# Last layer of the down projection: where the final column group's second token block is accumulated, squared and scaled in PSUM

A Trainium2 kernel in raw Bass, reviewed for correctness before it was run.

## The reference

~~~python
import math
import jax
import jax.numpy as jnp
from jax import lax
import numpy as np
D_MODEL = 2048
BATCH = 1
SEQ = 256
DEPTH = 2
CHUNK = 64
Q_BLOCK = 128
N_MEM = 256
MAX_OFFSET = 4096
H_A = 4
DK_A = 64
DV_A = 2 * DK_A
H_B = 6
D_B = 128
FORGET_BIAS_CENTRE = 2.0
H_C = 6
Q_LORA = 512
KV_LORA = 256
D_NOPE = 64
D_ROPE = 32
DV_C = 128
ROPE_THETA = 10000.0
D_MIX = H_A * DV_A + H_B * D_B + H_C * DV_C
SPLIT_SIZES = (H_A * 2 * DK_A, H_A * 2 * DK_A, H_A * DV_A,
               H_B * D_B, H_B * D_B, H_B * D_B, H_B,
               Q_LORA, KV_LORA, D_ROPE)
D_IN = 2 * H_A * 2 * DK_A + H_A * DV_A + 3 * H_B * D_B + H_B + Q_LORA + KV_LORA + D_ROPE
N_BUCKETS = 32
MAX_DISTANCE = 512
H_X = 4
D_X = 128
D_FF = 4096
CONV_W = 3
EPS = 1e-6
NEG_INF = -1e30
kernel_name = "hymba_style_diff_fox_mla_streaming_trunk"
def _split_points():
    pts, acc = [], 0
    for s in SPLIT_SIZES[:-1]:
        acc += s
        pts.append(acc)
    return pts
def rms(x):
    xf = x.astype(jnp.float32)
    return (xf * lax.rsqrt(jnp.mean(xf * xf, axis=-1, keepdims=True) + EPS)).astype(x.dtype)
def rmsnorm(x, g):
    return rms(x) * g.astype(x.dtype)
def rope_angles(positions, dtype):
    inv = ROPE_THETA ** (-jnp.arange(0, D_ROPE, 2, dtype=jnp.float32) / D_ROPE)
    ang = positions.astype(jnp.float32)[..., None] * inv
    return jnp.cos(ang).astype(dtype), jnp.sin(ang).astype(dtype)
def apply_rope(t, cos, sin):
    t1, t2 = t[..., :D_ROPE // 2], t[..., D_ROPE // 2:]
    return jnp.concatenate([t1 * cos - t2 * sin, t2 * cos + t1 * sin], axis=-1)
def t5_bucket(rel):
    half = N_BUCKETS // 2
    max_exact = half // 2
    ret = jnp.where(rel > 0, half, 0)
    n = jnp.abs(rel)
    nf = jnp.maximum(n, 1).astype(jnp.float32)
    large = max_exact + (jnp.log(nf / max_exact) / math.log(MAX_DISTANCE / max_exact)
                         * (half - max_exact)).astype(jnp.int32)
    large = jnp.minimum(large, half - 1)
    return ret + jnp.where(n < max_exact, n, large)
def to_blocks(t):
    b, s = t.shape[0], t.shape[1]
    t = t.reshape((b, s // Q_BLOCK, Q_BLOCK) + t.shape[2:])
    return jnp.moveaxis(t, 1, 0)
def from_blocks(t):
    t = jnp.moveaxis(t, 0, 1)
    return t.reshape((t.shape[0], t.shape[1] * t.shape[2]) + t.shape[3:])
def hybrid_mixer(h, positions, rel_bias, w_in, b_forget, lam, lam_init,
                 q_norm, kv_norm, w_uq, w_ukv, head_norm, w_out):
    B, S, _ = h.shape
    f32 = jnp.float32
    qa, ka, va, qb, kb, vb, fb, cq, ckv, kr = jnp.split(h @ w_in, _split_points(), axis=-1)
    qa = qa.reshape(B, S, H_A, 2, DK_A)
    ka = ka.reshape(B, S, H_A, 2, DK_A)
    va = va.reshape(B, S, H_A, DV_A)
    lam = lam.astype(f32)
    lam_val = jnp.exp(jnp.sum(lam[0] * lam[1])) - jnp.exp(jnp.sum(lam[2] * lam[3])) + lam_init
    qb = qb.reshape(B, S, H_B, D_B)
    kb = kb.reshape(B, S, H_B, D_B)
    vb = vb.reshape(B, S, H_B, D_B)
    log_f = jax.nn.log_sigmoid(fb.astype(f32) + b_forget.astype(f32))
    cum_f = jnp.cumsum(log_f, axis=1)
    cum_f_k = jnp.transpose(cum_f, (0, 2, 1))
    cq = rmsnorm(cq, q_norm)
    ckv = rmsnorm(ckv, kv_norm)
    qc = (cq @ w_uq).reshape(B, S, H_C, D_NOPE + D_ROPE)
    kvc = (ckv @ w_ukv).reshape(B, S, H_C, D_NOPE + DV_C)
    qn, qr = qc[..., :D_NOPE], qc[..., D_NOPE:]
    kn, vc = kvc[..., :D_NOPE], kvc[..., D_NOPE:]
    cos, sin = rope_angles(positions, h.dtype)
    qr = apply_rope(qr, cos[:, :, None], sin[:, :, None])
    kr = apply_rope(kr, cos, sin)
    k_idx = jnp.arange(S)
    def attend_block(args):
        blk, qa_b, qb_b, fq_b, qn_b, qr_b, pq_b = args
        q_idx = blk * Q_BLOCK + jnp.arange(Q_BLOCK)
        chunk_ok = (k_idx[None, :] // CHUNK) <= (q_idx[:, None] // CHUNK)
        frame_ok = k_idx[None, :] <= q_idx[:, None]
        bucket = t5_bucket(positions[:, None, :] - pq_b[:, :, None])
        bias = jnp.moveaxis(rel_bias[bucket], -1, 1)[:, :, None].astype(f32)
        s_a = jnp.einsum('bqhmd,bkhmd->bhmqk', qa_b, ka).astype(f32) * DK_A ** -0.5 + bias
        p_a = jax.nn.softmax(jnp.where(chunk_ok, s_a, NEG_INF), axis=-1)
        p_a = p_a[:, :, 0] - lam_val * p_a[:, :, 1]
        o_a = jnp.einsum('bhqk,bkhd->bqhd', p_a.astype(va.dtype), va)
        s_b = (jnp.einsum('bqhd,bkhd->bhqk', qb_b, kb).astype(f32) * D_B ** -0.5
               + jnp.transpose(fq_b, (0, 2, 1))[..., None] - cum_f_k[:, :, None, :])
        p_b = jax.nn.softmax(jnp.where(frame_ok, s_b, NEG_INF), axis=-1)
        o_b = jnp.einsum('bhqk,bkhd->bqhd', p_b.astype(vb.dtype), vb)
        s_c = (jnp.einsum('bqhd,bkhd->bhqk', qn_b, kn)
               + jnp.einsum('bqhr,bkr->bhqk', qr_b, kr)).astype(f32) * (D_NOPE + D_ROPE) ** -0.5
        p_c = jax.nn.softmax(jnp.where(chunk_ok, s_c, NEG_INF), axis=-1)
        o_c = jnp.einsum('bhqk,bkhd->bqhd', p_c.astype(vc.dtype), vc)
        return o_a, o_b, o_c
    n_blk = S // Q_BLOCK
    o_a, o_b, o_c = lax.map(attend_block, (jnp.arange(n_blk), to_blocks(qa), to_blocks(qb),
                                           to_blocks(cum_f), to_blocks(qn), to_blocks(qr),
                                           to_blocks(positions)))
    o_a = rms(from_blocks(o_a)) * (1.0 - lam_init)
    o_b = rms(from_blocks(o_b))
    o_c = rms(from_blocks(o_c))
    o = jnp.concatenate([o_a.reshape(B, S, -1), o_b.reshape(B, S, -1), o_c.reshape(B, S, -1)],
                        axis=-1) * head_norm.astype(h.dtype)
    return o @ w_out
def memory_xattn(h, mem_n, wq, wkv, wo):
    B, S, _ = h.shape
    q = (h @ wq).reshape(B, S, H_X, D_X)
    k, v = jnp.split(mem_n @ wkv, 2, axis=-1)
    k = k.reshape(B, N_MEM, H_X, D_X)
    v = v.reshape(B, N_MEM, H_X, D_X)
    s = jnp.einsum('bqhd,bkhd->bhqk', q, k).astype(jnp.float32) * D_X ** -0.5
    p = jax.nn.softmax(s, axis=-1)
    o = jnp.einsum('bhqk,bkhd->bqhd', p.astype(v.dtype), v).reshape(B, S, H_X * D_X)
    return o @ wo
def conv_ffn(h, w_up, conv_w, conv_b, w_down):
    S = h.shape[1]
    u = h @ w_up
    up = jnp.pad(u, ((0, 0), (CONV_W - 1, 0), (0, 0)))
    c = conv_b.astype(h.dtype)
    for tap in range(CONV_W):
        c = c + up[:, tap:tap + S] * conv_w[tap]
    gate, val = jnp.split(c, 2, axis=-1)
    return (jax.nn.gelu(gate, approximate=True) * val) @ w_down
def setup_inputs(seed: int = 0) -> dict:
    key = jax.random.key(seed)
    ks = jax.random.split(key, 22)
    f32 = jnp.float32
    def nrm(k, shape, scale):
        return jax.random.normal(k, shape, f32) * scale
    def gain(k, shape):
        return 1.0 + 0.05 * jax.random.normal(k, shape, f32)
    x = nrm(ks[0], (BATCH, SEQ, D_MODEL), 1.0)
    mem = nrm(ks[1], (BATCH, N_MEM, D_MODEL), 1.0)
    offset = jax.random.randint(ks[2], (BATCH, 1), 0, MAX_OFFSET, dtype=jnp.int32)
    positions = offset + jnp.arange(SEQ, dtype=jnp.int32)[None, :]
    rel_bias = nrm(ks[3], (N_BUCKETS, H_A), 0.5)
    w_in = nrm(ks[4], (DEPTH, D_MODEL, D_IN), D_MODEL ** -0.5)
    b_forget = FORGET_BIAS_CENTRE + 0.5 * jax.random.normal(ks[5], (DEPTH, H_B), f32)
    lam = nrm(ks[6], (DEPTH, 4, DK_A), 0.1)
    q_norm = gain(ks[7], (DEPTH, Q_LORA))
    kv_norm = gain(ks[8], (DEPTH, KV_LORA))
    w_uq = nrm(ks[9], (DEPTH, Q_LORA, H_C * (D_NOPE + D_ROPE)), Q_LORA ** -0.5)
    w_ukv = nrm(ks[10], (DEPTH, KV_LORA, H_C * (D_NOPE + DV_C)), KV_LORA ** -0.5)
    head_norm = gain(ks[11], (DEPTH, D_MIX))
    w_out = nrm(ks[12], (DEPTH, D_MIX, D_MODEL), D_MIX ** -0.5)
    norm_gains = gain(ks[13], (DEPTH, 6, D_MODEL))
    mem_norm = gain(ks[14], (DEPTH, D_MODEL))
    wq_x = nrm(ks[15], (DEPTH, D_MODEL, H_X * D_X), D_MODEL ** -0.5)
    wkv_x = nrm(ks[16], (DEPTH, D_MODEL, 2 * H_X * D_X), D_MODEL ** -0.5)
    wo_x = nrm(ks[17], (DEPTH, H_X * D_X, D_MODEL), (H_X * D_X) ** -0.5)
    w_up = nrm(ks[18], (DEPTH, D_MODEL, 2 * D_FF), D_MODEL ** -0.5)
    conv_w = nrm(ks[19], (DEPTH, CONV_W, 2 * D_FF), CONV_W ** -0.5)
    conv_b = nrm(ks[20], (DEPTH, 2 * D_FF), 0.02)
    w_down = nrm(ks[21], (DEPTH, D_FF, D_MODEL), D_FF ** -0.5)
    return {"x": x, "mem": mem, "positions": positions, "rel_bias": rel_bias,
            "w_in": w_in, "b_forget": b_forget, "lam": lam, "q_norm": q_norm,
            "kv_norm": kv_norm, "w_uq": w_uq, "w_ukv": w_ukv, "head_norm": head_norm,
            "w_out": w_out, "norm_gains": norm_gains, "mem_norm": mem_norm,
            "wq_x": wq_x, "wkv_x": wkv_x, "wo_x": wo_x, "w_up": w_up,
            "conv_w": conv_w, "conv_b": conv_b, "w_down": w_down}
def reference(x, mem, positions, rel_bias, w_in, b_forget, lam, q_norm, kv_norm, w_uq, w_ukv,
              head_norm, w_out, norm_gains, mem_norm, wq_x, wkv_x, wo_x, w_up, conv_w, conv_b,
              w_down):
    for i in range(DEPTH):
        g = norm_gains[i]
        lam_init = 0.8 - 0.6 * math.exp(-0.3 * i)
        h = rmsnorm(x, g[0])
        y = hybrid_mixer(h, positions, rel_bias, w_in[i], b_forget[i], lam[i], lam_init,
                         q_norm[i], kv_norm[i], w_uq[i], w_ukv[i], head_norm[i], w_out[i])
        x = x + rmsnorm(y, g[1])
        mem_n = rmsnorm(mem, mem_norm[i])
        h = rmsnorm(x, g[2])
        x = x + rmsnorm(memory_xattn(h, mem_n, wq_x[i], wkv_x[i], wo_x[i]), g[3])
        h = rmsnorm(x, g[4])
        x = x + rmsnorm(conv_ffn(h, w_up[i], conv_w[i], conv_b[i], w_down[i]), g[5])
    return x
_drawn_inputs = setup_inputs
def setup_inputs(seed=0):
    import zlib
    import numpy as np
    out = dict(_drawn_inputs(seed))
    spreads = {}
    factors = {'conv_b': 2.82}
    for name, (base, spread) in spreads.items():
        noise = np.random.default_rng([zlib.crc32(name.encode()), seed]).standard_normal(out[name].shape)
        drawn = base * np.exp(spread * noise) if base else spread * noise
        out[name] = jnp.asarray(drawn.astype(out[name].dtype))
    for name, factor in factors.items():
        out[name] = (out[name] * factor).astype(out[name].dtype)
    return out
~~~

## The kernel before

This version failed with a data race:

~~~text
PsumBankConflict: PSUM bank conflict (core 0): Activation READ(ps) and the earlier PE WRITE(ps) both use PSUM bank 3, partitions 0-31, and nothing orders them: the earlier instruction is PE instruction #10430 and engine Activation is only synchronized with PE instructions through #10412. Two engines may not access one 2048-byte PSUM bank within the same 32-partition quadrant at the same time, reads included and whether or not their bytes overlap (here partitions 0-127 on PE and 0-127 on Activation): the bank is one single-ported RAM per partition and the hardware does not arbitrate. On trn2 the NEFF runs to completion and NRT reports TRAINIUM_NC_ERROR_TYPE_PSUM_COLLISION (NRT_EXEC_COMPLETED_WITH_ERR, code 1004), a colliding read can return corrupted data and a colliding Activation or DVE write is mostly dropped; measured for every pairing of a PE write, an Activation read or write and a DVE read or write in one block, clean across quadrants and across banks. Order the two with a semaphore wait, or put them on different banks. (neuron-cc's scheduler fences such pairs, in a pass concourse does not run; Tile serializes the accesses to each PSUM bank.)
Prior Instruction I-9735 :  PE Matmult out=[dt.float32@ps_set+1792:[[4096, 128], [1, 256]]] in=[dt.float32r@w_hi_50_set+3840:[[4096, 128], [1, 256]], dt.float32r@act_t_96_set+16256:[[16384, 128], [1, 128]]] start_tensor_calc=False stop_tensor_calc=True tile_size=(128, 128) tile_position=(0, 0)  update:S[split_free]++1
[cut]
~~~

Parts that the change does not touch are left out, as marked.

~~~python
from contextlib import ExitStack
import numpy as np
import concourse.bass as bass
from concourse import mybir
F32 = mybir.dt.float32
F32R = mybir.dt.float32r
BF16 = mybir.dt.bfloat16
I32 = mybir.dt.int32
ALU = mybir.AluOpType
ACT = mybir.ActivationFunctionType
AX = mybir.AxisListType.X
P = 128
D, SEQ, DEPTH = 2048, 256, 2
TB = SEQ // P
KC = D // P
H_A, DK_A, H_B, D_B, H_C = 4, 64, 6, 128, 6
Q_LORA, KV_LORA, D_NOPE, D_ROPE = 512, 256, 64, 32
D_FF, H_X, D_X, CHUNK = 4096, 4, 128, 64
DQ_C = D_NOPE + D_ROPE
EPS, NEG = 1e-6, -1e30
HEADS = H_A + H_B + H_C
HR = D_ROPE // 2
C_QA, C_KA, C_VA, C_QB, C_KB, C_VB = 0, 512, 1024, 1536, 2304, 3072
C_F, C_CQ, C_CKV = 3840, 3846, 4358
PW = 1024
RAW = 8
SPL = 4
W_IN_GROUPS = [
# ... lines 29 to 37 left out
N_IN = sum(g[2] for g in W_IN_GROUPS)
P_OUT = N_IN
P_MEMK = P_OUT + 32
P_WQ = P_MEMK + 8
P_MEMV = P_WQ + 8
P_WO = P_MEMV + 8
P_UP = P_WO + 8
UPG = 16
P_DOWN = P_UP + 8 * UPG
NPIECES = P_DOWN + 64
SEVEN = [0, 2, 4, 6, 8, 10]
PASS_HEAD, PASS_TAIL = [1, 3], [[14, 15], [12, 14, 15]]
PASS_MID = [[5, 0, 7, 2, 9, 4, 11, 6, 13, 8, 12, 10], [0, 5, 2, 7, 4, 9, 6, 11, 8, 13, 10]]
COMBS = UPG // 2 - 1
DOWN_RAW, DOWN_SPLITS, DOWN_FREED = [], [], []
# ... lines 53 to 73 left out
NSPLITS = P_DOWN + len(DOWN_SPLITS)
assert len(DOWN_RAW) == 64 and NSPLITS % SPL == 0
SEVEN_AT = [P_DOWN + i for i, s in enumerate(DOWN_SPLITS) if s[0] == "A"]
LAST_SEVEN = [P_DOWN + max(i for i, s in enumerate(DOWN_SPLITS) if s[0] == "C" and s[1] == q) for q in range(2)]
# ... lines 78 to 80 left out
G_OUT = len(W_IN_GROUPS)
G_MEMK, G_WQ, G_MEMV, G_WO, G_DOWN, NGROUPS = G_OUT + 4, G_OUT + 6, G_OUT + 8, G_OUT + 9, G_OUT + 13, G_OUT + 17
HEAD_ORDER = [10, 11, 12, 13, 14, 15, 4, 5, 6, 7, 8, 9, 0, 1, 2, 3]
OUT_HEAD = 6
OUT_ORDER = ([(0, j) for j in range(OUT_HEAD)] + [(1, j) for j in range(OUT_HEAD)]
# ... lines 86 to 88 left out
NCOL = CCONV + 16 * UPG
RBF, RINIT = 0, H_B
NROW = RINIT + 2
NEAR = [1, 2, 3, 4, 5, 6, 7, 8, 14, 23, 39, 64, 108, 182, 305]
EDGES = [-t + 1 for t in NEAR] + NEAR
EDGE_ROWS = 32
NEVER = -3.0e38
C_INV, C_EDGE, C_PLUS, C_MINUS, C_SEL, C_H1 = 0, D_ROPE // 2, D_ROPE // 2 + 1, D_ROPE // 2 + 5, D_ROPE // 2 + 9, D_ROPE // 2 + 25
C_FSGN = C_H1 + DEPTH * KC
C_FSUB, C_FLO, C_FA, C_FONE, C_FNEG, C_FPOS = [C_FSGN + 1 + i for i in range(5)] + [C_FSGN + 6 + H_B]
NCONST = C_FPOS + H_B
BIAS_ROUNDS = [(0, i, 4, P) for i in range(2)] + [(1, i, 2, SEQ) for i in range(4)]
RSQRT_BITS = float(0x5f3759df)
SQ_DB = float(np.float32(np.sqrt(D_B)))
HEAD_SEQ = [("C", h) for h in range(H_C)] + [("B", h) for h in range(H_B)] + [("A", h) for h in range(H_A)]
def jobs_of(n):
    return [(n, m) for m in range(2 if HEAD_SEQ[n][0] == "A" else 1)]
JOB = {}
# ... lines 107 to 109 left out
BATCHES = {H_A + H_B: (HEADS, H_C - 1), H_A: (H_A + H_B, H_C + H_B - 1), 0: (H_A, HEADS - 1)}
BUSY_START, BUSY_WO, BUSY_LAYER = 11, 20, 13
OUT_BLOCKS = ((0, 3), (3, 5), (5, 7), (7, 8))
POOLED = (3, 4)
FFN_TURN = [
# ... lines 115 to 129 left out
LAYER_TURN = [
# ... lines 131 to 248 left out
LAYER_STEPS = [layer_steps(layer) for layer in range(DEPTH)]
STEPS = LAYER_STEPS[-1]
# ... lines 251 to 261 left out
BANKED = ("latent_T", "latent_qk_T", "head_T", "O", "T", "forget_scan", "R", "h1", "h1_0", "h1_1", "h2", "h3", "h3_0", "h3_1",
# ... lines 263 to 274 left out
ITEM = {key: w for w, key in enumerate(bank_items())}
LAST_ITEMS = {(layer, b): max((w, key) for key, w in ITEM.items() if key[0] == layer and w % 4 == b)[1]
              for layer in range(DEPTH) for b in range(4)}
GROUP = {g[0]: i for i, g in enumerate(W_IN_GROUPS)}
GROUP_END = {}
# ... lines 280 to 291 left out
T_GROUPS = [i for i, g in enumerate(W_IN_GROUPS) if g[1] == "T"] + [G_MEMK, G_MEMK + 1, G_WQ, G_WQ + 1]
T_BEFORE = dict(zip(T_GROUPS, [None] + T_GROUPS))
LATENT_CHUNKS = [[0, 1], [2], [3], [4], [5]]
TSPLITTED = ("latent_T", "head_T", "h1", "h1_0", "h1_1", "h2", "h3", "h3_0", "h3_1", "XO")
TSPLIT = {key: n for n, key in enumerate(k for k in ITEM if k[1][0] in TSPLITTED)}
# ... lines 297 to 303 left out
def build(nc, stream, x_in, x_t_in, mem_in, mem_t_in, pos_in, consts_in, cols_in, rows_in, lam_in, gains_in, out):
    with ExitStack() as ctx:
        def sem(name):
            return ctx.enter_context(nc.semaphore(name))
        base = (nc.sbuf_base + 31) // 32 * 32
        K = 1024
# ... lines 310 to 320 left out
        BIG = 112 * K
# ... lines 322 to 368 left out
        SCR = 176 * K
# ... lines 370 to 429 left out
        ps = ctx.enter_context(nc.psum_tensor("ps", [P, 8, 512], F32))
# ... lines 431 to 568 left out
        def score_tile_slot(n):
            return JOB[(n, 0)] % 3
        def acc(l, g, b):
            return ps[:, 2 * acc_slot(l, g) + b, :]
        def bank(l, item):
# ... lines 574 to 592 left out
        bias_hbm0 = nc.dram_tensor("bias_hbm0", (4 * H_A, 4, 8 * P), F32, kind="Internal").ap()
        comb_hbm = nc.dram_tensor("comb_hbm", (DEPTH * COMBS, P, 4 * 2 * P), F32, kind="Internal").ap()
        f_hbm = nc.dram_tensor("f_hbm", (DEPTH, H_B, SEQ), F32, kind="Internal").ap()
        r_hbm = nc.dram_tensor("r_hbm", (DEPTH + 1, SEQ), F32, kind="Internal").ap()
        bias_hbm1 = nc.dram_tensor("bias_hbm1", (4 * H_A, 4, 8 * SEQ), F32, kind="Internal").ap()
# ... lines 598 to 651 left out
        def _(pe):
# ... lines 653 to 666 left out
            for l in range(DEPTH):
# ... lines 668 to 676 left out
                def take_piece(p):
                    pe.wait_ge(lo_ready, l * NSPLITS + p + 1)
                def nat_mm(g, slot, c0, src, chunks, width, first, last, col=0, woff=0, tbs=range(TB)):
                    hi = w_hi[:, slot, woff:woff + len(chunks) * width].rearrange("p (c n) -> p c n", n=width)
                    lo = w_lo[:, slot, woff:woff + len(chunks) * width].rearrange("p (c n) -> p c n", n=width)
# ... lines 682 to 690 left out
                    return mm
                def t_mm(g, slot, src, chunks, first, last):
                    hi = w_hi[:, slot, :].rearrange("p (c n) -> p c n", n=256)
                    lo = w_lo[:, slot, :].rearrange("p (c n) -> p c n", n=256)
# ... lines 695 to 787 left out
                def piece(p):
# ... lines 789 to 797 left out
                    elif p < P_MEMV:
# ... lines 799 to 803 left out
                        for t in range(2):
                            if tiles == "mem_T":
                                pe.wait_ge(mem_tile, l * 8 + (2 * j + t + 1))
                            else:
                                tile_ready((tiles, 2 * j + t))
                        t_mm(G_MEMK + k, p % SPL, src, range(4 * j, 4 * j + 4), j == 0, j == 3).then_inc(split_free, 1)
                    elif p < P_WO:
                        j = p - P_MEMV
# ... lines 812 to 866 left out
                for step in LAYER_STEPS[l]:
# ... lines 868 to 954 left out
                    elif kind == "latent_T":
                        pe.wait_ge(c_scaled, l + 1)
                        b = take_bank(step)
                        for kk, c in enumerate(LATENT_CHUNKS[step[1]]):
                            src = cq[:, :, c * P:(c + 1) * P] if c < 4 else ckv[:, :, (c - 4) * P:(c - 3) * P]
                            for tb in range(TB):
                                mm = pe.transpose(b[:, kk * SEQ + tb * P:kk * SEQ + (tb + 1) * P], src[:, tb, :], ident[:])
                        mm.then_inc(bank_done, 1)
                    elif kind == "latent_qk_T":
                        h = step[1]
                        pe.wait_ge(k_cat_ready, l + 1)
                        b = take_bank(step)
                        for a, src in enumerate((q_nat, k_cat)):
                            for tb in range(TB):
                                mm = pe.transpose(b[0:DQ_C, a * SEQ + tb * P:a * SEQ + (tb + 1) * P], src[:, tb, h, :], ident[:])
                        mm.then_inc(bank_done, 1)
                    elif kind == "forget_scan":
# ... lines 972 to 1053 left out
                def seven_products(s, q, j):
                    n = seven(s)
                    first, last = j == SEVEN[0], j == SEVEN[-1]
                    g0, g1 = G_DOWN + 2 * q, G_DOWN + 2 * q + 1
                    a11, a12, a22 = [[act_t[:, 2 * j + c, part, tb * P:(tb + 1) * P] for part in range(2)]
                                     for c, tb in ((0, 0), (1, 0), (1, 1))]
                    s1, s3, s2, s4 = [[comb[:, n % 2, i, part, :] for part in range(2)] for i in range(4)]
                    take_piece(s)
                    product(ps[:, 4, :], *a11, s % SPL, 0, first, last)
                    product(acc(l, g0, 0), *a12, s % SPL, 512, False, False).then_inc(split_free, 1)
                    take_piece(s + 1)
                    pe.wait_ge(comb_got[n % 2], 16 * (l * len(SEVEN_AT) // 2 + n // 2 + 1))
                    product(acc(l, g1, 0), *s4, (s + 1) % SPL, 0, False, False).then_inc(split_free, 1)
                    take_piece(s + 2)
                    product(ps[:, 5, :], *s1, (s + 2) % SPL, 0, first, last)
                    product(ps[:, 6, :], *s3, (s + 2) % SPL, 512, first, last).then_inc(split_free, 1)
                    take_piece(s + 3)
                    product(ps[:, 7, :], *s2, (s + 3) % SPL, 0, first, last)
                    product(acc(l, g0, 1), *a22, (s + 3) % SPL, 512, False, False).then_inc(split_free, 1)
                pe.wait_ge(up_free[0], l * (UPG // 2) + UPG // 2 + 1)
                for i, (kind, q, j, k, _) in enumerate(DOWN_SPLITS):
                    s = P_DOWN + i
                    if kind == "A":
                        if s == SEVEN_AT[0]:
                            pe.wait_ge(up_free[1], l * (UPG // 2) + UPG // 2 + 1)
                        seven_products(s, q, j)
                    if kind != "N":
                        continue
                    if j == PASS_HEAD[0]:
                        take_acc(G_DOWN + k)
                    if q == 1 and j == PASS_TAIL[q][0] and k % 2 == 1:
                        pe.wait_ge(odd_merged, 2 * l + q + 1)
                    if s >= NSPLITS - (2 if l < DEPTH - 1 else len(PASS_TAIL[q])):
                        continue
                    take_piece(s)
                    if q == 0:
                        pe.wait_ge(act_ready, l * UPG + j + 1)
                    nat_mm(G_DOWN + k, s % SPL, 0, act_t, [2 * j, 2 * j + 1], 512, j == PASS_HEAD[0],
                           j == PASS_TAIL[q][-1]).then_inc(split_free, 1)
                if l == DEPTH - 1:
                    for i, j in enumerate(PASS_TAIL[1]):
                        down_tile(G_DOWN + 3, NSPLITS - len(PASS_TAIL[1]) + i, j, 0)
                    for half in range(2):
                        dst = acc(l, G_DOWN + 3, 1)[:, 256 * half:256 * half + 256]
                        for i, j in enumerate(PASS_TAIL[1]):
                            slot, last = (NSPLITS - len(PASS_TAIL[1]) + i) % SPL, j == PASS_TAIL[1][-1]
                            for c in range(2):
                                s_hi, s_lo = [act_t[:, 2 * j + c, part, P:2 * P] for part in range(2)]
                                hi, lo = [w[:, slot, 512 * c + 256 * half:512 * c + 256 * half + 256] for w in (w_hi, w_lo)]
                                pe.matmul(dst, s_hi, hi, start=False, stop=False, skip_group_check=True)
                                pe.matmul(dst, s_hi, lo, start=False, stop=False, skip_group_check=True)
                                mm = pe.matmul(dst, s_lo, hi, start=False, stop=last and c == 1, skip_group_check=True)
                            if half == 1:
                                mm.then_inc(split_free, 1)
                            elif last:
                                mm.then_inc(down_half, 1)
        @block.scalar
        def _(act):
            def split_hi(slot, rslot, landed_count, piece_count, width=PW):
                act.wait_ge(landed[rslot], landed_count)
                act.wait_ge(split_free, piece_count)
                act.activation(w_hi[:, slot, 0:width], raw[:, rslot, 0:width], ACT.Copy).then_inc(hi_ready, 1)
            act.dma_start(consts[:], consts_in).then_inc(first_here, 16)
            def hi_tile(dst, chunks, gains, b):
                for kk, c in enumerate(chunks):
                    kw = {} if gains is None else {"scale": gains[kk]}
                    ins = act.activation(dst[:, c, 0, :], b[:, kk * SEQ:(kk + 1) * SEQ], ACT.Copy, **kw)
                ins.then_inc(tsplit_hi, 1)
# ... lines 1122 to 1147 left out
            for l in range(DEPTH):
                def split(p):
                    split_hi(p % SPL, p % RAW, raw_landed(l, p)[1], l * NSPLITS + p + 1, piece_width(p))
                def split_down(s):
# ... lines 1152 to 1162 left out
                    else:
# ... lines 1164 to 1166 left out
                        c = 0 if kind == "B" else 2
                        act.activation(w_hi[:, s % SPL, :], psum_b[:, c:c + 2, :].rearrange("p a n -> p (a n)"),
                                       ACT.Copy).then_inc(hi_ready, 1)
                def split_dyn(p0, j, i, per):
# ... lines 1171 to 1186 left out
                def x_stats(k, half):
                    if l == 0 and k == 0:
                        act.wait_ge(x_here[2 * half], 16)
                        act.wait_ge(x_here[2 * half + 1], 16)
# ... lines 1191 to 1193 left out
                    for tb in range(TB):
                        ins = act.activation(junk[:, 1024 * tb:1024 * tb + 1024], x[:, tb, 1024 * half:1024 * half + 1024],
                                             ACT.Square, accum_out=xsq[:, tb, half:half + 1])
                    ins.then_inc(x_sq, 1)
                    if half == 1 and x_by_scalar(l, k):
                        act.wait_ge(x_sq, l * 6 + (2 * k + 2))
                        act.wait_ge(xpart_ready, x_by_scalar(l, k))
# ... lines 1201 to 1203 left out
                def t_evac_lo(g):
                    group_done(g)
                    if T_BEFORE[g] is not None:
                        act.wait_ge(*acc_read(l, T_BEFORE[g]))
                    act.activation(t_lo[:], ps[:, 2 * acc_slot(l, g):2 * acc_slot(l, g) + 2, SEQ:2 * SEQ], ACT.Copy).then_inc(t_lo_ready, 1)
                def y_squares(g, yk, tbs=range(TB)):
                    group_done(g)
# ... lines 1211 to 1216 left out
                    for tb in tbs:
                        if tb == 1:
                            act.wait_ge(y_half, l * 10 + yk + (1 if yk < 7 else 0))
                        act.activation(junk[:, 512 * tb:512 * tb + 512], acc(l, g, tb), ACT.Square,
                                       accum_out=ysq[:, tb, yk % 4:yk % 4 + 1]).then_inc(y_sq, 1)
                def y_square(layer, k, tb):
# ... lines 1223 to 1228 left out
                    act.wait_ge(*last_square(layer, k, -1))
                    act.activation(junk[:, 512 * tb:512 * tb + 512], acc(layer, last_group(k), tb), ACT.Square,
                                   accum_out=ysq[:, tb, 3:4]).then_inc(y_sq, 1)
                    act.wait_ge(*last_square(layer, k, tb))
# ... lines 1233 to 1240 left out
                for step in LAYER_STEPS[l]:
# ... lines 1242 to 1244 left out
                    if kind == "high":
                        step = step[1]
                        kind = step[0]
                    if kind == "split" and l == 0 and step[1] < 2 * SPL:
                        continue
                    if kind in ("split", "hi"):
# ... lines 1251 to 1255 left out
                    elif kind == "evac":
# ... lines 1257 to 1263 left out
                        if gi == G_MEMV:
                            act.wait_ge(rstm_ready, 1)
                            act.wait_ge(memv_first, l + 1)
                            act.activation(vx[:, 0, :], acc(l, gi, 0), ACT.Copy, scale=rst_m[:, 0:1]).then_inc(vx_first, 1)
                            group_done(gi)
                            act.activation(vx[:, 1, :], acc(l, gi, 1), ACT.Copy, scale=rst_m[:, 1:2]).then_inc(acc_free[acc_slot(l, gi)], 1)
                            continue
                        if gi >= G_MEMK:
# ... lines 1272 to 1328 left out
                    elif step == ("latent", "squares"):
                        act.wait_ge(*acc_read(l, GROUP["ckv"]))
                        for tb in range(TB):
                            ins = act.activation(junk[:, 1024 + tb * 256:1280 + tb * 256], ckv[:, tb, 0:256], ACT.Square,
                                                 accum_out=ssq[:, 2 + tb:3 + tb])
                        ins.then_inc(lat_sq, 1)
# ... lines 1335 to 1351 left out
                    elif kind == "osq":
# ... lines 1353 to 1358 left out
                        for tb in range(TB):
                            ins = act.activation(junk_o[:, tb, :], o_nat[:, tb, col * P:(col + 1) * P], ACT.Square,
                                                 accum_out=o_sq[:, tb, col:col + 1])
                        ins.then_inc(osq_ready, 1)
# ... lines 1363 to 1385 left out
                    elif kind == "mem_stats":
# ... lines 1387 to 1389 left out
                        if tb == 1:
                            act.wait_ge(mem_sq, 1)
                        act.activation(junk[:], m_nat[:, tb, :], ACT.Square, accum_out=ssq[:, tb:tb + 1]).then_inc(mem_sq, 1)
                    elif kind == "XS":
                        h = step[1]
# ... lines 1395 to 1404 left out
                    elif kind == "latent_qk_T":
                        h = step[1]
                        if l == 0 and h == 2:
                            act.wait_ge(bias_put, 128)
                        b = read_bank(step)
# ... lines 1410 to 1433 left out
                def up_tail(i, half, j):
                    g = i * 2 + half
                    if j == 0:
                        act.wait_ge(*pieces_used(l, i * 16 + (P_UP + 8 * half + 8)))
                        act.wait_ge(up_free[1 - half], l * (UPG // 2) + i + (1 + half))
                        act.activation(up_u[:], ps[:, 4 * half:4 * half + 4, SEQ:2 * SEQ], ACT.Copy).then_inc(up_lo_ready, 1)
                    if j == 3:
                        act.wait_ge(up_conv_ready, l * UPG + g + 1)
# ... lines 1442 to 1460 left out
                for j in range(8):
                    up_split(UPG // 2 - 1, 1, j)
                    up_tail(UPG // 2 - 1, 0, j)
                for s in range(P_DOWN + SPL, NSPLITS + (2 if l < DEPTH - 1 else 0)):
                    up_tail(UPG // 2 - 1, 1, tail_at(s))
                    split_down(s)
                    if s == P_DOWN + 20:
                        act.wait_ge(act_ready, l * UPG + UPG)
                        act.wait_ge(comb_put, 16 * (l * COMBS + COMBS + 1))
                        act.dma_start(gain_f[:], gains_in[l * 3 + 2].partition_broadcast(P)).then_inc(gain_here, 16)
                        act.activation(lamv[:, 5:6], ident[:, 0:1], ACT.Sqrt)
                    for q in range(2):
                        if s == LAST_SEVEN[q] + 1:
                            act.wait_ge(*pieces_used(l, LAST_SEVEN[q] - 2))
                            if l + q > 0:
                                act.wait_ge(even_merged, 2 * l + q)
                            act.activation(m1_s[:], ps[:, 4, :], ACT.Copy).then_inc(m1_copied, 1)
                    for k in range(3):
                        if s == down_end(k) + SPL - 1 and (k < 2 or l == DEPTH - 1):
                            y_squares(G_DOWN + k, 8 + k)
                    if s >= NSPLITS:
                        y_squares(G_DOWN + 2, 10, (s - NSPLITS,))
                if l == DEPTH - 1:
                    y_square(l, 2, 0)
                    act.wait_ge(down_half, 1)
                    act.activation(junk[:, 512:768], acc(l, G_DOWN + 3, 1)[:, 0:256], ACT.Square,
                                   accum_out=ysq[:, 1, 3:4]).then_inc(end_half, 1)
                    act.wait_ge(*pieces_used(l, NSPLITS))
                    act.wait_ge(end_part, 1)
                    act.activation(junk[:, 768:1024], acc(l, G_DOWN + 3, 1)[:, 256:512], ACT.Square,
                                   accum_out=ysq[:, 1, 2:3]).then_inc(end_half, 1)
                    act.wait_ge(end_half, 2)
                    act.activation(ydev[:, 1:2], ysq[:, 1, 2:3], ACT.Sqrt, scale=1.0 / D, bias=ypart[:, 1, 1:2]).then_inc(ydev_ready, 1)
        @block.vector
        def _(dve):
            st = Steps(dve, dve_step)
            def split_lo(slot, rslot, count, width=PW):
                dve.wait_ge(hi_ready, count)
                dve.tensor_tensor(w_lo[:, slot, 0:width], raw[:, rslot, 0:width],
                                  w_hi[:, slot, 0:width].bitcast(F32), ALU.subtract).then_inc(lo_ready, 1)
            dve.sem_inc(up_mul_ready, 1)
            dve.sem_inc(comb_put, 16)
            for s in range(2):
                dve.sem_inc(acc_free[s], 1)
                dve.sem_inc(up_free[s], 1)
            for b in range(4):
                dve.sem_inc(bank_free[b], 1)
            def lo_tile(dst, chunks, gains, b):
                for kk, c in enumerate(chunks):
                    src, hi = b[:, kk * SEQ:(kk + 1) * SEQ], dst[:, c, 0, :].bitcast(F32)
                    if gains is None:
                        ins = dve.tensor_tensor(dst[:, c, 1, :], src, hi, ALU.subtract)
                    else:
                        ins = dve.scalar_tensor_tensor(dst[:, c, 1, :], src, gains[kk], hi, ALU.mult, ALU.subtract)
                return ins
            def lo_half(dst, chunks, gains, b, tb):
# ... lines 1517 to 1565 left out
            def rsqrt(out, a, b, parts):
                o = a
                for src, n, w in parts:
                    dve.tensor_scalar(var[:, o:o + w], src, 1.0 / n, EPS, ALU.mult, ALU.add)
                    ins = dve.tensor_scalar(nvar[:, o:o + w], src, -0.5 / n, -0.5 * EPS, ALU.mult, ALU.add)
                    o += w
                assert o == b
# ... lines 1573 to 1600 left out
            for l in range(DEPTH):
                def split(p):
                    split_lo(p % SPL, p % RAW, l * NSPLITS + p + 1, piece_width(p))
                def split_down(s):
# ... lines 1605 to 1614 left out
                    else:
                        c = 0 if kind == "B" else 2
                        dve.wait_ge(hi_ready, l * NSPLITS + s + 1)
                        dve.tensor_tensor(w_lo[:, s % SPL, :], psum_b[:, c:c + 2, :].rearrange("p a n -> p (a n)"),
                                          w_hi[:, s % SPL, :].bitcast(F32), ALU.subtract).then_inc(lo_ready, 1)
                def first_sums(s):
# ... lines 1621 to 1627 left out
                    dve.wait_ge(*raw_landed(l, ra))
                    dve.wait_ge(*raw_landed(l, rb))
                    dve.tensor_tensor(psum_b[:, 0:2, :], raw[:, ra % RAW:rb % RAW + 1, 0:512],
                                      raw[:, rb % RAW, :].rearrange("p (a n) -> p a n", n=512), ALU.add).then_inc(b_sums, 1)
                def other_sums(s):
                    ra, rb = [(P_DOWN + DOWN_SPLITS[s - P_DOWN + d][4]) % RAW for d in range(2)]
                    n = 3 * (l * len(SEVEN_AT) + seven(s))
                    dve.wait_ge(b_sums, n + 1)
                    dve.tensor_tensor(psum_b[:, 2, :], psum_b[:, 0, :], raw[:, rb, 512:1024], ALU.add).then_inc(b_sums, 1)
                    dve.wait_ge(b_sums, n + 2)
                    dve.tensor_tensor(psum_b[:, 3, :], psum_b[:, 2, :], raw[:, ra, 512:1024], ALU.add).then_inc(b_sums, 1)
                def merge_sums(q):
                    w5, w7, x57 = [psum_b[:, c, :] for c in range(3)]
                    dve.wait_ge(*pieces_used(l, LAST_SEVEN[q] + 1))
                    dve.wait_ge(m1_copied, 2 * l + q + 1)
                    st.done(dve.tensor_tensor(w5, ps[:, 7, :], m1_s[:], ALU.subtract))
                    st.done(dve.tensor_tensor(w7, ps[:, 6, :], w5, ALU.add))
                    st.done(dve.tensor_tensor(w5, ps[:, 5, :], w5, ALU.add))
                    st.done(dve.tensor_tensor(x57, ps[:, 6, :], w5, ALU.add))
                def merge_odd(q):
                    g = G_DOWN + 2 * q + 1
                    if q == 0:
                        dve.wait_ge(*pieces_used(l, GROUP_END[g]))
                    dve.tensor_tensor(acc(l, g, 0), acc(l, g, 0), psum_b[:, 0, :], ALU.add)
                    st.done(dve.tensor_tensor(acc(l, g, 1), acc(l, g, 1), psum_b[:, 2, :], ALU.add))
                    dve.sem_inc(odd_merged, 1)
                def merge_even(q):
                    g = G_DOWN + 2 * q
                    dve.wait_ge(*pieces_used(l, GROUP_END[g]))
                    dve.tensor_tensor(acc(l, g, 0), acc(l, g, 0), m1_s[:], ALU.add)
                    st.done(dve.tensor_tensor(acc(l, g, 1), acc(l, g, 1), psum_b[:, 1, :], ALU.subtract))
                    dve.sem_inc(even_merged, 1)
                def split_dyn(p0, j, i, per):
                    q = p0 + j
                    split_lo(q % SPL, q % RAW, l * NSPLITS + i * per + (q + 1))
                def read_bank(item):
                    dve.wait_ge(*item_done(l, item))
                    return bank(l, item)
                def free_bank(ins, item):
                    ins.then_inc(bank_free[ITEM[(l, item)] % 4], 1)
                def tsplit(item):
                    dve.wait_ge(tsplit_hi, TSPLIT[(l, item)] + 1)
                    if item[0] in ("h1_0", "h1_1", "h3_0", "h3_1"):
                        free_bank(lo_half(*tsplit_job(item, l), bank(l, item), int(item[0][3])), item)
                    else:
                        free_bank(lo_tile(*tsplit_job(item, l), bank(l, item)), item)
                def t_evac(g, dst, factors):
                    dve.wait_ge(t_lo_ready, l * len(T_GROUPS) + T_GROUPS.index(g) + 1)
                    st.done(dve.tensor_tensor(dst, ps[:, 2 * acc_slot(l, g):2 * acc_slot(l, g) + 2, 0:SEQ], t_lo[:], ALU.add))
                    dve.tensor_tensor(dst, dst, factors[:].unsqueeze(1).to_broadcast([P, 2, SEQ]), ALU.mult).then_inc(
                        acc_free[acc_slot(l, g)], 1)
                def y_gain(g, yk, yt, gt):
# ... lines 1680 to 1682 left out
                    for tb in (1, 0):
                        if tb == 0:
                            dve.wait_ge(y_sq, l * 24 + 2 * yk + 1)
                        ins = dve.tensor_tensor(yt[:, 2 * k:2 * k + 2, tb, :],
                                                acc(l, g, tb).rearrange("p (b n) -> p b n", n=256),
                                                gt[:, 512 * k:512 * k + 512].rearrange("p (b n) -> p b n", n=256), ALU.mult)
                        if tb == 1:
# ... lines 1690 to 1727 left out
                def y_last(layer, k, tb):
                    yt, gt = (y_a, gain_a) if k == 1 else (y_f, gain_f)
                    dve.wait_ge(*last_square(layer, k, tb))
                    st.done(dve.tensor_tensor(yt[:, 6:8, tb, :], acc(layer, last_group(k), tb).rearrange("p (b n) -> p b n", n=256),
                                              gt[:, 1536:2048].rearrange("p (b n) -> p b n", n=256), ALU.mult))
                def upd_tile(k, tb, i):
                    yt = y_a if k == 1 else y_f
                    c = slice(256 * i, 256 * i + 256)
                    dve.scalar_tensor_tensor(x[:, tb, c], yt[:, i, tb, :], rst[:, tb:tb + 1], x[:, tb, c],
                                             ALU.mult, ALU.add).then_inc(x_tile0 if tb == 0 else x_ready, 1)
                    if k == 1 and i == 0:
                        dve.sem_inc(root_ready, 1)
                def x_update(yt, i):
# ... lines 1741 to 1745 left out
                for step in LAYER_STEPS[l]:
# ... lines 1747 to 1749 left out
                    if kind == "low":
                        step = step[1]
                        kind = step[0]
                    if kind == "split" and l == 0 and step[1] < 2 * SPL:
                        continue
                    if kind in ("split", "lo"):
# ... lines 1756 to 1995 left out
                def up_tail(i, half, j):
                    g = i * 2 + half
                    if j == 0:
                        dve.wait_ge(up_lo_ready, l * UPG + g + 1)
                        dve.tensor_tensor(up_u[:], ps[:, 4 * half:4 * half + 4, 0:SEQ], up_u[:], ALU.add).then_inc(up_sum, 1)
                        dve.wait_ge(up_sum, l * UPG + g + 1)
                        dve.tensor_tensor(up_u[:], up_u[:], r_t[:].unsqueeze(1).to_broadcast([P, 4, SEQ]), ALU.mult).then_inc(
# ... lines 2003 to 2046 left out
                for j in range(8):
                    up_split(UPG // 2 - 1, 1, j)
                    up_tail(UPG // 2 - 1, 0, j)
                for s in range(P_DOWN + SPL, NSPLITS + (2 if l < DEPTH - 1 else 0)):
                    up_tail(UPG // 2 - 1, 1, tail_at(s))
                    split_down(s)
                    for q in range(2):
                        if s == LAST_SEVEN[q] + SPL - 1:
                            merge_sums(q)
                            if q == 1:
                                merge_odd(q)
                    for k in range(3):
                        if s == down_end(k) + SPL - 1:
                            (merge_odd if k % 2 else merge_even)(k // 2)
                        if s == down_end(k) + SPL - 1 + (k == 2 and l < DEPTH - 1):
                            y_gain(G_DOWN + k, 8 + k, y_f, gain_f)
                    if s + 2 in SEVEN_AT:
                        first_sums(s + 2)
                    if s + 1 in SEVEN_AT:
                        other_sums(s + 1)
                if l == DEPTH - 1:
                    def last_update(tb, b0, b1):
                        xs = x[:, tb, 256 * b0:256 * b1].rearrange("p (b n) -> p b n", n=256)
                        dve.scalar_tensor_tensor(xs, y_f[:, b0:b1, tb, :], rst[:, tb:tb + 1], xs,
                                                 ALU.mult, ALU.add).then_inc(out_ready, 1)
                    def last_gain(b):
                        c = 256 * (b - 6)
                        return dve.tensor_tensor(y_f[:, b, 1, :], acc(l, G_DOWN + 3, 1)[:, c:c + 256],
                                                 gain_f[:, 256 * b:256 * b + 256], ALU.mult)
                    y_part(l, 2)
                    y_last(l, 2, 0)
                    y_root(l, 2, 0)
                    for b0, b1 in OUT_BLOCKS[:2]:
                        last_update(0, b0, b1)
                    dve.wait_ge(end_half, 1)
                    p0, p1, p2 = [ypart[:, 1, c:c + 1] for c in range(3)]
                    dve.scalar_tensor_tensor(p2, ysq[:, 1, 3:4], -0.5 / D, p2, ALU.mult, ALU.add)
                    st.done(dve.scalar_tensor_tensor(p1, ysq[:, 1, 3:4], 1.0 / D, p1, ALU.mult, ALU.add))
                    dve.sem_inc(end_part, 1)
                    for b0, b1 in OUT_BLOCKS[2:]:
                        last_update(0, b0, b1)
                    st.done(last_gain(6))
                    c = slice(1, 2)
                    dve.wait_ge(end_half, 2)
                    dve.scalar_tensor_tensor(nvar[:, c], ysq[:, 1, 2:3], -0.5 / D, p2, ALU.mult, ALU.add)
                    dve.wait_ge(ydev_ready, 4 * l + 4)
                    st.done(dve.reciprocal(rst[:, c], ydev[:, c]))
                    st.done(dve.tensor_scalar(rtmp[:, c], rst[:, c], rst[:, c], nvar[:, c], ALU.mult, ALU.mult))
                    st.done(dve.scalar_tensor_tensor(rst[:, c], rtmp[:, c], 1.5, rst[:, c], ALU.add, ALU.mult))
                    for b0, b1 in OUT_BLOCKS[:3]:
                        last_update(1, b0, b1)
                        if b0 == 0:
# ... lines 2099 to 2101 left out
        def _(pool):
# ... lines 2103 to 2132 left out
            pool.sem_inc(bias_done, 1)
            for l in range(DEPTH):
                pool.wait_ge(par_here, l * 48 + 48)
                pool.sem_inc(gate, 1)
                def factor_row(n, src, dst, here):
                    pool.dma_start(r_hbm[n].rearrange("(t p) -> p t", p=P), src[:], allow_slow_non_contiguous=True).then_inc(r_put, 16)
                    pool.wait_ge(r_put, 16 * (n + 1))
                    pool.dma_start(dst[:], r_hbm[n].partition_broadcast(P)).then_inc(here, 16)
# ... lines 2141 to 2176 left out
def _stream(w):
    def piece(rows_cols, chunks):
# ... lines 2179 to 2182 left out
        return a
    out = np.zeros((DEPTH * NPIECES, P, PW), np.float32)
    n = 0
    def put(mat, chunks):
        nonlocal n
        rows_ = chunks * P
        for k in range(mat.shape[0] // rows_):
            out[n] = piece(mat[k * rows_:(k + 1) * rows_], chunks)
            n += 1
    for l in range(DEPTH):
        w_in, uq, ukv = w["w_in"][l], w["w_uq"][l], w["w_ukv"][l]
        f = w_in[:, C_F:C_F + H_B]
# ... lines 2195 to 2220 left out
        for k, j in DOWN_RAW:
            put(w["w_down"][l][256 * j:256 * j + 256, 512 * k:512 * k + 512], 2)
    assert n == DEPTH * NPIECES
    return out
def kernel(**inputs):
    import concourse.bacc as bacc
    from concourse.bass_utils import run_bass_kernel_spmd
    w = {k: np.ascontiguousarray(v) for k, v in inputs.items()}
    cols = np.zeros((DEPTH, P, NCOL), np.float32)
    rows = np.zeros((DEPTH, NROW), np.float32)
    gains = np.zeros((DEPTH * 3, D), np.float32)
    consts = np.zeros((P, NCONST), np.float32)
    for l in range(DEPTH):
# ... lines 2234 to 2285 left out
    args = [nc.dram_tensor(n, a.shape, mybir.dt.from_np(a.dtype), kind="ExternalInput").ap() for n, a in arrays.items()]
    out = nc.dram_tensor("out", (SEQ, D), F32, kind="ExternalOutput").ap()
# ... lines 2288 to 2291 left out
~~~

## The change

The last tile of the final layer is finished in two 256-column halves, so that ScalarE can square the first half while TensorE still accumulates the second. The two halves now live in separate PSUM banks: the first stays in its accumulator, and the second moves to bank 5, which the seven-product scheme no longer needs by then. VectorE moves the second half's partial sum as part of the odd merge, by writing the merged result directly into bank 5. The matmuls, the second square and the last gain then address the new place.

~~~diff
--- before.py
+++ after.py
@@ -1093,9 +1093,9 @@
                 if l == DEPTH - 1:
                     for i, j in enumerate(PASS_TAIL[1]):
                         down_tile(G_DOWN + 3, NSPLITS - len(PASS_TAIL[1]) + i, j, 0)
                     for half in range(2):
-                        dst = acc(l, G_DOWN + 3, 1)[:, 256 * half:256 * half + 256]
+                        dst = (acc(l, G_DOWN + 3, 1) if half == 0 else ps[:, 5, :])[:, 0:256]
                         for i, j in enumerate(PASS_TAIL[1]):
                             slot, last = (NSPLITS - len(PASS_TAIL[1]) + i) % SPL, j == PASS_TAIL[1][-1]
                             for c in range(2):
                                 s_hi, s_lo = [act_t[:, 2 * j + c, part, P:2 * P] for part in range(2)]
@@ -1486,9 +1486,9 @@
                     act.activation(junk[:, 512:768], acc(l, G_DOWN + 3, 1)[:, 0:256], ACT.Square,
                                    accum_out=ysq[:, 1, 3:4]).then_inc(end_half, 1)
                     act.wait_ge(*pieces_used(l, NSPLITS))
                     act.wait_ge(end_part, 1)
-                    act.activation(junk[:, 768:1024], acc(l, G_DOWN + 3, 1)[:, 256:512], ACT.Square,
+                    act.activation(junk[:, 768:1024], ps[:, 5, 0:256], ACT.Square,
                                    accum_out=ysq[:, 1, 2:3]).then_inc(end_half, 1)
                     act.wait_ge(end_half, 2)
                     act.activation(ydev[:, 1:2], ysq[:, 1, 2:3], ACT.Sqrt, scale=1.0 / D, bias=ypart[:, 1, 1:2]).then_inc(ydev_ready, 1)
         @block.vector
@@ -1648,9 +1648,13 @@
                     g = G_DOWN + 2 * q + 1
                     if q == 0:
                         dve.wait_ge(*pieces_used(l, GROUP_END[g]))
                     dve.tensor_tensor(acc(l, g, 0), acc(l, g, 0), psum_b[:, 0, :], ALU.add)
-                    st.done(dve.tensor_tensor(acc(l, g, 1), acc(l, g, 1), psum_b[:, 2, :], ALU.add))
+                    if q == 1 and l == DEPTH - 1:
+                        dve.tensor_tensor(ps[:, 5, 0:256], acc(l, g, 1)[:, 256:512], psum_b[:, 2, 256:512], ALU.add)
+                        st.done(dve.tensor_tensor(acc(l, g, 1)[:, 0:256], acc(l, g, 1)[:, 0:256], psum_b[:, 2, 0:256], ALU.add))
+                    else:
+                        st.done(dve.tensor_tensor(acc(l, g, 1), acc(l, g, 1), psum_b[:, 2, :], ALU.add))
                     dve.sem_inc(odd_merged, 1)
                 def merge_even(q):
                     g = G_DOWN + 2 * q
                     dve.wait_ge(*pieces_used(l, GROUP_END[g]))
@@ -2069,10 +2073,10 @@
                         xs = x[:, tb, 256 * b0:256 * b1].rearrange("p (b n) -> p b n", n=256)
                         dve.scalar_tensor_tensor(xs, y_f[:, b0:b1, tb, :], rst[:, tb:tb + 1], xs,
                                                  ALU.mult, ALU.add).then_inc(out_ready, 1)
                     def last_gain(b):
-                        c = 256 * (b - 6)
-                        return dve.tensor_tensor(y_f[:, b, 1, :], acc(l, G_DOWN + 3, 1)[:, c:c + 256],
+                        src = acc(l, G_DOWN + 3, 1) if b == 6 else ps[:, 5, :]
+                        return dve.tensor_tensor(y_f[:, b, 1, :], src[:, 0:256],
                                                  gain_f[:, 256 * b:256 * b + 256], ALU.mult)
                     y_part(l, 2)
                     y_last(l, 2, 0)
                     y_root(l, 2, 0)
~~~

## The check

The check is the build for the chip, then a run in the instruction-level simulator with its race detector on. The run must end, and the outputs must be finite and agree with the reference within bounds. The ways it can end:

A. it passes
B. a data race: two accesses to the same memory (SBUF, PSUM or DRAM) that nothing orders, a PSUM bank conflict among them
C. a semaphore race: a wait that different increments can meet, or an increment or clear that is not ordered with a wait and can change what the wait sees
D. deadlock or hang: instructions wait on each other for ever, whether the build finds the cycle, the simulator stops, or the run times out
E. NaN or inf turns up in an output or on the way
F. wrong values: finite, but they differ from the reference by more than the check allows
G. a read of memory that was never written or still holds another tile's data, or an access out of bounds
H. the build refuses the kernel: no space, an operand or instruction that the hardware rules do not allow, or a check of the builder such as low-precision accumulation
I. the chip stops the program with an error

## The review, before the run

**The old conflict.** ScalarE read bank 3 after `act.wait_ge(down_half, 1)`, which covers PE only through #10412. The second half is 3 pieces × 2 chunks × 3 matmuls = 18 instructions, which gives exactly #10430, and all 18 wrote bank 3. With `dst` on `ps[:, 5, :]` for half 1, the last PE write to bank 3 is the one that raises `down_half`. The first square is therefore ordered after every PE access to its bank.

**VectorE against ScalarE.** `last_gain(6)` runs before `dve.wait_ge(end_half, 2)`, so it may overlap the second square. It reads bank 3 and the square now reads bank 5. Its overlap with the first square is excluded by `dve.wait_ge(end_half, 1)`. `last_gain(7)` reads bank 5 like the second square, so it must not overlap that square. Its call is in the omitted lines, apparently under `if b0 == 0`, which is past the wait for 2.

**Is bank 5 free?** Its last PE writer before the tail is `product(ps[:, 5, :], *s1, ...)`. Its last reader is `dve.tensor_tensor(w5, ps[:, 5, :], w5, ALU.add)` in `merge_sums(1)`, wrapped in `st.done`. `merge_odd(1)` follows on the same engine. `merge_sums` waits for `pieces_used(l, LAST_SEVEN[q] + 1)`, so all seven products have landed. The visible code shows no later bank-5 work: the up groups have finished, there is no next layer, and `m1_s` comes from bank 4.

**VectorE write to PE accumulate.** PE waits for `odd_merged` at `2 * l + q + 1` = 4 when it meets k = 3, j = 12. That wait stands before the `continue` that skips the tail, so it still executes in the last layer. Two merges per layer give exactly 4, and the fourth is `merge_odd(1)`. The new bank-5 write has no `st.done` of its own. The next VectorE instruction has one, just as the merge of `acc(l, g, 0)` already relied on.

**Written-bits.** This place deserves the least trust. Half 1 uses `start=False` on data that VectorE wrote. The Trainium skill's PSUM page says VectorE writes neither set nor clear the bits, and that the stop flag has no observable effect. Bank 5 was written over all 512 columns, starting with `first` at j = 0 of this q, so the bits of columns 0–255 are set. The matmuls therefore add. The earlier group on bank 5 had been stopped, but every tail matmul passes `skip_group_check=True`.

**Indices.**
- The merge takes `acc[:, 256:512]` plus `psum_b[:, 2, 256:512]` into `ps[:, 5, 0:256]`.
- The weights still use `512 * c + 256 * half`.
- The square and `last_gain(7)` both read columns 0–255 of bank 5, with gain columns 1792–2047.
- In the last layer no visible code reads `acc(l, G_DOWN + 3, 1)[:, 256:512]` after the merge.
- Layer 0 and q = 0 keep the old path through the `else`.

**Second square against PE.** `act.wait_ge(*pieces_used(l, NSPLITS))` needs the three `split_free` increments that only half 1 raises. Bank 5 is therefore complete when it is read.

**Semaphores.** No increment or wait count changed. `end_half` reaches 2 only after `end_part`, which VectorE raises after its wait for 1, so neither wait is ambiguous. PE gains no wait, so no new cycle arises.

**Statistics.** ScalarE overwrites `ysq[:, 1, 2:3]` only after `end_part`, which follows `y_part`. The bias `ypart[:, 1, 1:2]` is updated under `st.done` before that. The root receives the squares of all four column groups once, and the Newton step uses the matching `p2`.

**Operand rules.** Each new VectorE add has one PSUM input, one SBUF input and an fp32 output. Each output fits one bank. The sums keep the same operands and order.

**What remains.** The closing VectorE lines and the output stores come after the point where the earlier run stopped, and a few of them are omitted. A latent ordering fault there is possible, but the visible part is consistently fenced.

Chances: A 86%, B 6%, C 1%, D 1%, E 1%, F 3%, G 1%, H 1%, I 0%.

Forecast: A

## The result

The version passed the check. It also gave the right result on a Trainium2 chip.

## Why

**What the earlier run pins down.** The message puts the conflict on bank 3. The PE write is #10430 at offset 1792, which is 3 × 512 + 256, the second half of the accumulator. Activation was ordered only through #10412. The tail has 3 pieces, 2 chunks and 3 matmuls per chunk, so each half is 18 instructions. 10430 − 18 = 10412, the matmul that raises `down_half`. The first square could therefore run while the second half was still being accumulated in the same bank. Different columns did not help, because the rule is per bank and quadrant.

**First square against PE.** Half 1 now goes to `ps[:, 5, :]`. After `down_half` no visible matmul writes bank 3, so `act.wait_ge(down_half, 1)` covers every PE access to it. Choosing other columns of bank 3 would have left the conflict in place.

**Second square against VectorE.** `st.done(last_gain(6))` comes after `end_part` is raised and before `dve.wait_ge(end_half, 2)`, so it may overlap the second square. In the earlier version both read bank 3, and two readers also count as a conflict. Now one reads bank 3 and the other bank 5. The first square cannot overlap `last_gain(6)`, because VectorE waits for `end_half` at 1 first.

**Bank 5 is idle when it is taken.** Its last products are covered by `dve.wait_ge(*pieces_used(l, LAST_SEVEN[q] + 1))`. Its last reader is `st.done(dve.tensor_tensor(w5, ps[:, 5, :], w5, ALU.add))`. `merge_odd(1)` follows on the same engine. Writing the partial sum into bank 5 ahead of that read would have destroyed a product that was still needed.

**VectorE write, then PE accumulation.** PE waits for `odd_merged` at 2 × 1 + 1 + 1 = 4. Two merges per layer over two layers give exactly 4. The wait stands before the `continue` that skips the tail pieces, so it is executed. The bank-5 add has no `st.done` of its own; it precedes an add on the same engine that has one.

**Adding instead of overwriting.** Half 1 uses `start=False` on a value VectorE put there. The Trainium skill's PSUM page says such a write leaves the written-bits alone, so the sum survives only where the bits are already set. The products with destination `ps[:, 5, :]` did that for the bank. A bank whose bits were clear in columns 0–255, or `start=True` on the first tail matmul, would have dropped the merged sum and given wrong values. Neither variant was run.

**All users moved together.** The merge, the matmuls, the second square and `last_gain(7)` all address columns 0–255 of bank 5. The weight slice keeps `512 * c + 256 * half`, and the gain slice still runs from 1792. A missed reader would have taken the stale half of bank 3. The `else` branch leaves layer 0 and q = 0 as they were.

**Not settled.** The bodies of `product`, `st.done` and `pieces_used`, and a few closing VectorE lines, are left out. The passing run shows no race and values within the bounds; it does not show each guard to be necessary.

## On a chip

The race detector checks the orderings of its own run, and a PSUM collision on silicon does not stop the program but can corrupt a read or drop a write, as the PSUM skill page states. That page also says the written-bits persist across programs; half 1 relies only on bits its own program set, as the code indicates. The version did give the right result on a Trainium2 chip.

## The review in hindsight

The forecast was right. The deciding step was counting the old conflict: "which gives exactly #10430, and all 18 wrote bank 3". That tied the message to half 1 and showed that moving half 1 removes every PE write to bank 3 after `down_half`.

The review then tested the new bank rather than trusting it: the last reader in `merge_sums`, the `odd_merged` count of 4, and the written-bits behind `start=False`. It also noticed that `last_gain(6)` may overlap the second square, a pair of readers that shared bank 3 before and no longer does.

The written-bits step took it that the products cover all 512 columns of bank 5. The destination `ps[:, 5, :]` supports this, though the body of `product` is left out. No real flaw shows.

## What to carry to other kernels

When two engines work on parts of one PSUM bank, splitting the columns does not separate them; order the two with a semaphore wait or give each part its own bank, and check pairs of readers as well as writer against reader. When a partial sum moves to another bank, find that bank's last reader and writer, and confirm that matmuls of the same kernel have left its written-bits set where later matmuls will accumulate without a start flag. Then follow every user of the old address, and check that the wait before the first accumulation covers the move.
